# A change to a kernel

A Trainium2 kernel in raw Bass. Each change is traced through the code before it is run; then its result is given, and at the end why.

## The inputs

From the reference program:

~~~python
D_MODEL = 1024
BATCH = 1
SEQ = 256
DEPTH = 1
NSA_WIDTH = D_MODEL // 2
POOL_WIDTH = D_MODEL // 4
SGU_WIDTH = D_MODEL // 4
MIX_WIDTH = NSA_WIDTH + POOL_WIDTH + SGU_WIDTH
NSA_HEADS = 8
NSA_KV_GROUPS = 2
HEADS_PER_GROUP = NSA_HEADS // NSA_KV_GROUPS
HEAD_DIM = NSA_WIDTH // NSA_HEADS
KV_WIDTH = NSA_KV_GROUPS * HEAD_DIM
GATE_WIDTH = NSA_HEADS * 3
CMP_STRIDE = 16
CMP_LEN = 2 * CMP_STRIDE
CMP_HIDDEN = 2 * HEAD_DIM
SEL_BLOCK = 64
SEL_TOPK = 16
N_LOCAL_SEL = 2
SEL_RATIO = SEL_BLOCK // CMP_STRIDE
SEL_AGG = (1.0, 2.0, 2.0, 2.0, 1.0)
FORCE_SCORE = 1e9
WINDOW = 512
Q_BLOCK = 128
REL_BUCKETS = 32
REL_MAX_DIST = 1024
POOL_WINDOWS = (2, 4, 8, 16)
POOL_GROUPS = len(POOL_WINDOWS)
POOL_CH = POOL_WIDTH // POOL_GROUPS
SGU_GROUPS = 4
SGU_CH = SGU_WIDTH // SGU_GROUPS
SGU_CHUNK = 128
IN_WIDTHS = (NSA_WIDTH, KV_WIDTH, KV_WIDTH, KV_WIDTH, KV_WIDTH, KV_WIDTH, KV_WIDTH,
             GATE_WIDTH, POOL_WIDTH, SGU_WIDTH, SGU_WIDTH)
MEM_LEN = 256
def setup_inputs(seed=0):
    out = dict(first_inputs(seed))
    for name, value in second_inputs(seed + 1).items():
        if name != "x":
            out[name + "_2"] = value
    return out
def setup_inputs(seed=0):
    import zlib
    import numpy as np
    out = dict(_drawn_inputs(seed))
    spreads = {}
    factors = {'cmp_b1': 8.0,
     'cmp_b2': 8.0,
     'sgu_norm_b': 8.0,
     'conv_b': 6.794,
     'norm_mix_2': 5.807,
     'gdn_norm_2': 8.0,
     'dsa_q_norm_2': 8.0,
     'dsa_k_norm_2': 8.0,
     'conv_dw_b_2': 8.0,
     'conv_ln_g_2': 64.0,
     'conv_ln_b_2': 43.938,
     'norm_mem_2': 8.0,
     'norm_cross_2': 8.0,
     'xa_q_norm_2': 8.0,
     'xa_k_norm_2': 8.0,
     'norm_mlp_2': 15.185}
    for name, (base, spread) in spreads.items():
        noise = np.random.default_rng([zlib.crc32(name.encode()), seed]).standard_normal(out[name].shape)
        drawn = base * np.exp(spread * noise) if base else spread * noise
        out[name] = __import__('jax').numpy.asarray(drawn.astype(out[name].dtype))
    for name, factor in factors.items():
        out[name] = (out[name] * factor).astype(out[name].dtype)
    return out
~~~

## The kernel

This version passes the check below. Parts that the changes do not touch are left out, as marked.

~~~python
from contextlib import ExitStack
import numpy as np
import concourse.bass as bass
from concourse import mybir
F32 = mybir.dt.float32
F32R = mybir.dt.float32r
ALU = mybir.AluOpType
ACT = mybir.ActivationFunctionType
AX = mybir.AxisListType.X
P = 128
SEQ = 256
TT = SEQ // P
D = 1024
# ... lines 14 to 18 left out
GROUPS = 2
HG = HEADS // GROUPS
HEAD_ORDER = tuple(g * HG + i for i in range(HG) for g in range(GROUPS))
DK = 64
# ... lines 23 to 33 left out
GDN_HEADS = 4
CHUNK = 64
NCHUNK = SEQ // CHUNK
# ... lines 37 to 40 left out
XA_HEADS = 4
# ... lines 42 to 51 left out
def columns(spec):
    at, out = 0, {}
    for name, width in spec:
        out[name] = (at, at + width)
        at += width
    return out, at
# ... lines 58 to 65 left out
CON, NCON = columns([
    ("ident", 128), ("neg_half", 8), ("eps", 8), ("root_scale", 1), ("root_bias", 1), ("pick_col", 16),
# ... lines 68 to 74 left out
def shape_constants():
# ... lines 76 to 81 left out
    same = row // CHUNK == col // CHUNK
    put("ident", np.eye(P))
# ... lines 84 to 100 left out
    put("chunk_keep", np.tile((t % CHUNK != 0).astype(np.float32), (4, 1)))
# ... lines 102 to 114 left out
SPLIT_PRODUCTS = ("mk", "mv", "out", "mq", "wo", "up", "down", "qkv", "z", "out2", "xq", "xwo", "m1", "m2")
# ... lines 116 to 124 left out
def plan():
    tiles = []
# ... lines 127 to 129 left out
    tiles.extend((n,) for n in ("q0", "q1", "bias_row", "kcvc", "kskw", "vsvw", "gates", "pool", "u", "v", "cmp_h", "cmp_kv"))
# ... lines 131 to 146 left out
    tiles.extend((n,) for n in ("ug0", "ug1", "cq", "ck", "abw", "ab", "dq", "dqi", "dk"))
    tiles.append(("qkv", 0))
# ... lines 149 to 152 left out
    norm("mem2")
    tiles.extend((("xk", 0), ("row_sum", "l")))
    tiles.extend(("dl", t, par) for t in range(TT) for par in range(2))
    tiles.extend((("ln_var",), ("xk", 1)))
    tiles.extend(("row_all", "l", i) for i in range(4))
    tiles.extend((("cols",), ("dr", 0), ("dr", 1), ("br", 0), ("br", 1), ("row_sum", "xk")))
    tiles.extend((n, t) for n in ("kA", "vA", "kk", "qk") for t in range(TT))
    tiles.extend(("dpT", t, par) for t in range(TT) for par in range(2))
    tiles.append(("do",))
    tiles.extend(("row_all", "xk", i) for i in range(2))
    for level in range(LEVELS):
        for kind in ("y", "d", "dT"):
            if kind == "y" or level and (kind, level) != ("d", LEVELS - 1):
                tiles.extend((kind, level, t) for t in range(TT))
    tiles.extend((n, t) for n in ("gu", "gw") for t in range(TT))
# ... lines 168 to 176 stand in the diff
    tiles.extend(("xs", t, hp) for t in range(TT) for hp in range(2))
    tiles.extend(("xpT", t, hp) for t in range(TT) for hp in range(2))
    tiles.extend(("xo", c) for c in range(2))
    norm("mlp")
    tiles.extend(("m1", j) for j in range(MLP_UNITS))
    units = ["q0", "q1", "kcvc", "kskw", "vsvw", "gates", "pool", "u", "v", "cmp_w1k", "cmp_w1v"]
    for product in ("mk", "mv", "out", "mq", "wo"):
        units += [(product, c) for c in (MIX_ORDER if product == "out" else range(4))]
    for j in range(FFN_PAIRS + DOWN_LAG):
        if j < FFN_PAIRS:
            units.append(("up", j))
        if j >= DOWN_LAG and j % 2 == 1:
            units.append(("down", (j - DOWN_LAG) // 2))
    units += ["ug0", "ug1", "cq", "ck", "ab"] + [("qkv", i) for i in range(6)] + [("z", 0), ("z", 1)]
    units += [("xk", 0), ("xk", 1), ("xv", 0), ("xv", 1)] + [("out2", i) for i in MIX_ORDER]
    units += [("xq", 0), ("xq", 1), ("xwo", 0), ("xwo", 1)]
    for j in range(MLP_UNITS + MLP_LAG):
        if j < MLP_UNITS:
            units.append(("m1", j))
        if j >= MLP_LAG:
            units.append(("m2", j - MLP_LAG))
    fills = []
    for product in ("mv", "o", "out", "wo", "down", "xv", "out2", "xwo", "m2"):
        fills += [(product, i) for i in range(2 if product in ("o", "xv") else 4)]
    return tiles, units, fills
def block_kernel(nc, a, out):
    ctx = ExitStack()
    with ctx:
        def sb(name, shape):
            return ctx.enter_context(nc.sbuf_tensor(name, shape, F32))
        def sem(name):
            return ctx.enter_context(nc.semaphore(name))
# ... lines 209 to 219 left out
        with nc.sbuf_tensor("arena", [P, ARENA], F32) as arena:
# ... lines 221 to 227 left out
        bias_rows_dram = nc.dram_tensor("bias_rows_scratch", [HEADS, DIST_COLS], F32, kind="Internal").ap()
# ... lines 229 to 232 left out
        def cut(at, *shape):
            n = int(np.prod(shape))
            assert at + n <= ARENA
            v = arena[:, at:at + n]
            if len(shape) == 1:
                return v
            names = "abcd"[:len(shape)]
            return v.rearrange(f"p ({' '.join(names)}) -> p {' '.join(names)}", **dict(zip(names, shape)))
        def cut_split(at, *shape):
            n = int(np.prod(shape))
            assert at >= SPLIT_AT and at + n <= ARENA
            names = "abcd"[:len(shape)]
            return split[:, at - SPLIT_AT:at - SPLIT_AT + n].rearrange(
# ... lines 246 to 249 left out
        ident = conc("ident")
        gains = parc("gains").rearrange("p (s k) -> p s k", k=KD)
        tiles, units, fills = plan()
# ... lines 253 to 255 left out
        tile_full = sem("tile_full")
# ... lines 257 to 267 left out
        def reader(name):
            return tile_read[TILE[name] % NB]
        def acc(name):
            return accs[FILL[name] % 4]
        def acc_filled(name):
            return acc_full, FILL[name] + 1
# ... lines 274 to 302 left out
        last_down = SPLIT[("down", FFN_PAIRS // 2 - 1)]
# ... lines 304 to 353 left out
        row_roots = {tag: sem(f"row_roots_{tag}") for tag in ("l", "xk", "o")}
        scaled_o = sem("gdn_o_scaled")
        level_masked = sem("level_masked")
        first_invT = sem("first_invT_ready")
        xq_squares = sem("xq_squares_ready")
        mem2_in = sem("mem2_in")
        tap3 = sem("gdn_last_tap")
        silu_done = sem("gdn_silu_done")
        idx_sum = sem("index_scores_summed")
        idx_causal = sem("index_scores_causal")
        picked = sem("topk_picked")
        dmask_ready = sem("dsa_mask_ready")
        d_max = sem("dsa_neg_max")
        d_exp = sem("dsa_exp_done")
        d_weighed = sem("dsa_probs_weighed")
        softplus_ln = sem("softplus_ln_ready")
# ... lines 370 to 375 stand in the diff
        kb_ready = sem("kb_ready")
        qe_ready = sem("qe_ready")
        v_news = sem("v_new_ready")
        conv_out = sem("conv31_done")
        conv_out_low = sem("conv31_first_half_done")
        conv_sq_ready = sem("ln_squares_ready")
        conv_norm = sem("ln_normed")
        conv_mix = sem("conv_mix_ready")
        x_max = sem("cross_neg_max")
        x_weighed = sem("cross_probs_weighed")
        relu_sq = sem("mlp_squared")
        relu_high = sem("mlp_square_high")
        mix_tail = sem("mix_tail_ready")
        qT = cut(0, 4, SEQ)
        toeplitz = cut(1024, HEADS, SEQ)
# ... lines 391 to 433 left out
        phases = ((SPLIT_INPUTS, (None, 20480, 8704)), (("mk", "mv"), (None, 20480)),
                  (("out", "mq", "wo", "up", "down"), (None, 20480, 12288, 8192)),
                  (SPLIT_INPUTS_2 + ("qkv", "z"), (None, 20480)),
                  (("out2", "xq", "xwo", "m1", "m2"), (None, 12352, 20480, 8192)))
        for kinds, slots in phases:
            phase_units = [u for u in split_units if (u if isinstance(u, str) else u[0]) in kinds]
            for i, u in enumerate(phase_units):
                at = slots[i % len(slots)]
                slot_of_unit[u] = extra_slot.rearrange("p (s n) -> p s n", s=2) if at is None else cut_split(at, 2, 2048)
                overlapping = [v for v, where in in_slot.items() if where == at or None not in (where, at)
                               and abs(where - at) < 4096]
                held_before[u] = max(overlapping, key=split_units.index) if overlapping else None
                in_slot[u] = at
# ... lines 447 to 458 left out
        ab_cols = small[:, 0:TT * 8].rearrange("p (t n) -> p t n", t=TT)
        top8 = cut(3976, TT, 8)
        dsoft = cut(19704, TT, 2, DSA_HEADS)
        idx_score = [cut(4096 + 256 * t, P * (t + 1)) for t in range(TT)]
        dmask = [cut(4608 + 256 * t, P * (t + 1)) for t in range(TT)]
        relu_l = [[cut(5120 + 1024 * t + 512 * par, 2, P * (t + 1)) for par in range(2)] for t in range(TT)]
        dprobs = [cut(at, DSA_HEADS, P * (t + 1)) for t, at in enumerate((19720, 25600))]
        dprobsT = [cut(4096, 2, TT, SEQ), cut(20480, 2, TT, SEQ)]
        gate_s = cut(10240, 2, SEQ)
        y_pad = cut(10752, 2, CONV_TAPS - 1 + SEQ)
        conv_y = cut(11328, 2, SEQ)
        conv_sq = cut(11840, 2, SEQ)
        conv_term = [cut(9216 + SEQ * i, SEQ) for i in range(2)]
        qkv = cut(12352, 12, SEQ)
        zT = cut(16448, GDN_HEADS, SEQ)
        gate_rows = cut(15424, 4, SEQ)
        row_tmp = cut(17472, 2, SEQ)
        gate_cols = cut(18496, TT, 4, GDN_HEADS)
        state = cut(18528, GDN_HEADS, P)
        v_new = cut(19040, GDN_HEADS, P)
        a_rate = cut(19552, 1)
        kbT = cut(20480, GDN_HEADS, SEQ)
        qeT = cut(21504, GDN_HEADS, SEQ)
        exp_decay = cut(22528, GDN_HEADS, SEQ)
        xkT = cut(24576, XA_HEADS, SEQ)
        xv = post_gain[:, :].rearrange("p (s n) -> p s n", s=TT)
        AT, qkT, inv, invT, Y, bke, kdec, bv, u_n, wT = [
            [cut(1024 * i + 512 * t, GDN_HEADS, P) for t in range(TT)] for i in range(10)]
        l2_sq = cut(20480, 8, SEQ)
        AT_level = [[cut(at + 512 * t, GDN_HEADS, P) for t in range(TT)] for at in (9216, 8192)]
        oT = cut(2048, GDN_HEADS, SEQ)
        o_sq = cut(0, GDN_HEADS, SEQ)
        xqT = cut(0, XA_HEADS, SEQ)
        xq_sq = cut(1024, XA_HEADS, SEQ)
        xprobs = [cut(2048 + 1024 * t, XA_HEADS, SEQ) for t in range(TT)]
        xprobsT = cut(16448, XA_HEADS, TT, SEQ)
        xsoft = cut(18496, TT, 2, XA_HEADS)
# ... lines 496 to 502 left out
        root_rows = cut(17984, 2, SEQ)
        ROWS = {"l": (qkv[:, 0:8, :], l2_sq, 8, conc("root_scale")[0:8, :], conc("root_bias")[0:8, :], root_rows[0:8, 0, :]),
                "xk": (xkT, mixT[:, 0:4, :], 4, 1.0 / P, eps_col(EPS)[0:4, :], root_rows[0:4, 1, :]),
                "o": (oT, o_sq, 4, 1.0 / P, eps_col(EPS)[0:4, :], root_rows[0:4, 0, :])}
# ... lines 507 to 510 left out
        hT_free = {"mix": None, "memkv": full(("v",)), "mem": acc_filled(("mv", 3)), "ffn": full(("mq", 3))}
        hT_free.update({"mix2": full(("up", FFN_PAIRS - 1)), "mem2": full(("z", 1)), "cross": acc_filled(("xv", 1)),
# ... lines 513 to 524 left out
        for u in units:
# ... lines 526 to 528 left out
            if last_unit[product] == u:
                LAST_OF_UNIT[u] = acc_filled((product, 1 if product == "xv" else 3))
# ... lines 531 to 542 left out
        def source(u):
            at = {"q0": 0, "q1": 256, "kcvc": 512, "kskw": 768, "vsvw": 1024, "gates": 1280, "pool": 1304,
                  "u": 1560, "v": 1816}
            if u in at:
                n = 24 if u == "gates" else 256
                return (KD, n), cols(w_in, at[u], n)
# ... lines 549 to 554 left out
            kind, i = u
            wide = {"mk": "w_mk", "mq": "w_mq"}
            tall = {"mv": "w_mv", "out": "w_out", "wo": "w_mo", "down": "w_down"}
            if kind in wide:
                return (KD, 256), cols(a[wide[kind]].rearrange("(k p) c -> p k c", p=P), 256 * i, 256)
            if kind in tall:
                return (2, D), rows(a[tall[kind]], i)
            if kind == "up":
                return (KD, 256), cols(w_up, 256 * i, 256)
            if kind == "qkv":
                return (KD, 256), cols(w_in2, 256 * i, 256)
            if kind == "z":
                return (KD, 256), cols(w_in2, 1536 + 256 * i, 256)
            if kind == "xk":
                return (KD, 256), cols(xa_wkv, 256 * i, 256)
            if kind == "xv":
                return (4, 512), xa_wkv[:, 4 * i:4 * i + 4, 512:1024]
            if kind == "xq":
                return (KD, 256), cols(a["xa_wq"].rearrange("(k p) c -> p k c", p=P), 256 * i, 256)
            if kind == "m1":
                return (KD, 256), cols(a["mlp_w1"].rearrange("(k p) c -> p k c", p=P), 256 * i, 256)
            return (2, D), rows(a[{"out2": "w_out2", "xwo": "xa_wo", "m2": "mlp_w2"}[kind]], i)
# ... lines 577 to 604 left out
        def _(pool):
# ... lines 606 to 644 left out
            pool.wait_ge(consts_in, 16)
            link(pool.tensor_tensor(pool_s, pool_s, conc("inv_count").rearrange("p (c t) -> p c t", c=2), ALU.mult))
            pool.tensor_tensor(pool_d, pool_s, pool_a[:, :, 16:272], ALU.subtract).then_inc(pooled, 1)
            for t in range(TT):
                pool.wait_ge(sgu_stat, t + 1)
                link(pool.tensor_scalar(stat(("sgu", t), 1), stat(("sgu", t), 1), EPS, None, ALU.add))
                pool.tensor_tensor(stat(("sgu", t), 1), stat(("sgu", t), 1), conc("neg_half")[:, 0:1],
                                   ALU.pow).then_inc(sgu_rstd, 1)
            load_post_gain(0)
            for name in STATS:
                if name[0] in ("mem2", "cross", "mlp"):
                    continue
                if name[0] not in ("mix", "sgu"):
                    rstd(name, name[0].endswith("_post"))
                if name in (("mem", 1), ("ffn", 1)):
# ... lines 660 to 665 stand in the diff
            def conv_taps(first, end):
                for w in range(first, end):
                    term = conv_term[w % 2]
                    link(pool.tensor_scalar(term, y_pad[:, 1, w:w + SEQ], dw[:, 1, w:w + 1], None, ALU.mult))
                    ins = pool.tensor_tensor(conv_y[:, 1, :], conv_y[:, 1, :], term, ALU.add)
                    if w == CONV_TAPS - 1:
                        ins.then_inc(conv_out, 1)
                    else:
                        link(ins)
            def causal_index(t):
                pool.wait_ge(idx_sum, t + 1)
                pool.affine_select(out=idx_score[t], in_=idx_score[t], compare_op=ALU.is_ge, fill=FUTURE, base=P * t,
                                   pattern=[[-1, P * (t + 1)]], channel_multiplier=1).then_inc(idx_causal, 1)
            conv_taps(1, 18)
            causal_index(0)
# ... lines 681 to 689 left out
            for t in range(TT):
                pool.wait_ge(gamma_exp, t + 1)
                for h in range(GDN_HEADS):
                    pool.tensor_tensor(inv[t][:, h, :], Y[t][:, h, :], conc("tri_strict"), ALU.mult)
                for h in range(GDN_HEADS):
# ... lines 695 to 697 left out
            for level in range(LEVELS):
# ... lines 699 to 702 left out
                for t in range(TT):
                    pool.wait_ge(*(full(("y", level - 2, t)) if level >= 2 else drained(("kk", t))))
                    pool.tensor_tensor(AT_level[level % 2][t], AT[t], masks[:, level, :].unsqueeze(1).broadcast_to(
                        [P, GDN_HEADS, P]), ALU.mult).then_inc(level_masked, 1)
# ... lines 707 to 710 left out
        def _(act):
# ... lines 712 to 776 left out
            for kv in range(2):
                ins = act.activation(cmp_hT[:, kv, 0:30], bank(("cmp_h",))[:, 32 * kv:32 * kv + 30],
                                     ACT.Gelu_apprx_tanh, bias=b1[:, kv:kv + 1])
# ... lines 780 to 805 left out
            for t in range(TT):
                for half in range(2):
                    f = ("mv", 2 * t + half)
                    act.wait_ge(*acc_filled(f))
# ... lines 810 to 815 left out
            for i in range(2):
                act.wait_ge(*acc_filled(("o", i)))
# ... lines 818 to 823 left out
            def post_squares(product, stage):
                for t in range(TT):
                    act.wait_ge(*acc_filled((product, 2 * t + 1)))
# ... lines 827 to 880 left out
            post_squares("down", "down_post")
# ... lines 882 to 892 left out
                act.activation(sq, src, ACT.Sqrt, scale=scale, bias=eps_col(bias)).then_inc(reader(name), 1)
            act.wait_ge(*full(("normT", "mix2", 1, 1)))
            act.dma_start(xn[:, :, :], a["mem2"].rearrange("(t p) d -> p t d", p=P)).then_inc(mem2_in, 16)
            high_parts(upto("cq"))
            drain(("ug1",), gate_s, halves(("ug1",)), ACT.Sigmoid).then_inc(reader(("ug1",)), 1)
            act.wait_ge(mem2_in, 16)
            for t in range(TT):
                square(("mem2", t), [xn[:, t, :]])
            high_parts(upto("ck"))
            drain(("cq",), cqT, halves(("cq",))).then_inc(reader(("cq",)), 1)
            high_parts(upto(("qkv", 0)))
            drain(("ck",), ckvT, bank(("ck",))[:, 0:SEQ])
            act.activation(kidxT, bank(("ck",))[:, SEQ:512], ACT.Copy).then_inc(reader(("ck",)), 1)
            high_parts(upto(("qkv", 1)))
            name = ("abw",)
# ... lines 908 to 913 stand in the diff
            link(act.activation(row_tmp[0:4, 1, :], row_tmp[0:4, 0, :], ACT.Abs))
            link(act.activation(row_tmp[0:4, 1, :], row_tmp[0:4, 1, :], ACT.Exp, scale=-1.0))
            act.activation(a_rate[0:4, :], parc("a_log")[0:4, :], ACT.Exp)
            act.activation(row_tmp[0:4, 1, :], row_tmp[0:4, 1, :], ACT.Ln, bias=1.0).then_inc(softplus_ln, 1)
            drain(("dq",), dqT, halves(("dq",))).then_inc(reader(("dq",)), 1)
            drain(("dqi",), dqiT, halves(("dqi",))).then_inc(reader(("dqi",)), 1)
            drain(("dk",), dkT, bank(("dk",))[:, 0:SEQ])
            act.activation(dv, bank(("dk",))[:, SEQ:SEQ + P].rearrange("p (t d) -> p t d", t=TT), ACT.Copy
                           ).then_inc(reader(("dk",)), 1)
            act.wait_ge(*drained(("dk",)))
            across_squares("dq")
            across_squares("dk")
            gconv = parc("gdn_conv").rearrange("p (c w) -> p c w", w=4)
            def gdn_last_tap(i):
                name = ("qkv", i)
# ... lines 929 to 947 left out
            link(act.activation(row_tmp[0:4, 0, :], gate_rows[0:4, 3, :], ACT.Exp))
            act.activation(gate_rows[0:4, 2, :], gate_rows[0:4, 2, :], ACT.Exp).then_inc(decay_exp, 1)
# ... lines 950 to 961 left out
            def row_square(tag):
                raw, sq, n = ROWS[tag][:3]
# ... lines 964 to 966 left out
            def row_root(tag):
                _, _, n, scale, bias, roots = ROWS[tag]
                name = ("row_sum", tag)
                drain(name, roots, bank(name)[0:n, 0:SEQ], ACT.Sqrt, scale=scale, bias=bias).then_inc(reader(name), 1)
            act.wait_ge(silu_done, 6)
            row_square("l")
            drain(("xk", 0), xkT[:, 0:2, :], halves(("xk", 0))).then_inc(reader(("xk", 0)), 1)
# ... lines 974 to 989 left out
            drain(("xk", 1), xkT[:, 2:4, :], halves(("xk", 1))).then_inc(reader(("xk", 1)), 1)
            act.wait_ge(*drained(("xk", 1)))
            row_square("xk")
# ... lines 993 to 999 left out
            row_root("xk")
# ... lines 1001 to 1006 left out
            for level in range(1, LEVELS):
                for t in range(TT):
                    name = ("y", level, t)
                    drain(name, Y[t], bank(name)[:, :].rearrange("p (h d) -> p h d", h=GDN_HEADS)).then_inc(reader(name), 1)
            for t in range(TT):
                drain(("gu", t), u_n[t], bank(("gu", t))[:, :].rearrange("p (h d) -> p h d", h=GDN_HEADS)
                      ).then_inc(reader(("gu", t)), 1)
            for t in range(TT):
                drain(("gw", t), wT[t], bank(("gw", t))[:, :].rearrange("p (h d) -> p h d", h=GDN_HEADS)
                      ).then_inc(reader(("gw", t)), 1)
            high_parts(upto(("out2", MIX_ORDER[0])))
            for n in range(NCHUNK):
                name = ("go", n)
                drain(name, oT[:, :, CHUNK * n:CHUNK * n + CHUNK],
                      bank(name)[:, 0:4 * CHUNK].rearrange("p (h i) -> p h i", h=GDN_HEADS)).then_inc(reader(name), 1)
            act.wait_ge(*drained(("go", NCHUNK - 1)))
# ... lines 1023 to 1025 left out
            for t in range(TT):
                act.wait_ge(*acc_filled(("xv", t)))
# ... lines 1028 to 1077 left out
        def _(dve):
# ... lines 1079 to 1087 left out
            def drain_norm(stage):
# ... lines 1089 to 1092 left out
                def low_rows(t, half):
                    high, low = act_s[stage]
                    at = slice(4 * half, 4 * half + 4), slice(P * t, P * t + P)
                    dve.wait_ge(*high_there(("rows", stage, t, half)))
                    dve.tensor_tensor(low[:, *at], hT[:, *at], high[:, *at], ALU.subtract).then_inc(acts_low, 1)
                for t, half in pieces:
                    name = ("normT", stage, t, half)
                    dve.wait_ge(*full(name))
                    g = gains[:, GAIN[stage], 4 * half:4 * half + 4].unsqueeze(2).broadcast_to([P, 4, P])
# ... lines 1102 to 1126 left out
            for kv in range(2):
                for g in range(GROUPS):
                    v = pairs[:, kv, g, :].rearrange("p (c j e) -> p j c e", j=8, e=2)
                    for hi in range(2):
                        ins = dve.tensor_tensor(blocks[:, kv, 8 * hi:8 * hi + 8, g, :], v[:, :, hi:hi + NCMP, 0],
                                                pos[:, kv, 8 * hi:8 * hi + 8].unsqueeze(2).broadcast_to([P, 8, NCMP]), ALU.add)
# ... lines 1133 to 1191 left out
            dve.tensor_tensor(mixT[:, 4:6, :], bank(name)[:, :].rearrange("p (c t) -> p c t", c=2),
                              parc("pool_scale").unsqueeze(2).broadcast_to([P, 2, SEQ]), ALU.mult).then_inc(reader(name), 1)
            name = ("sgu_out",)
            dve.wait_ge(*full(name))
            for c in range(2):
                ins = dve.tensor_tensor(mixT[:, 6 + c, :].rearrange("p (t i) -> p t i", t=TT),
                                        bank(name)[:, SEQ * c:SEQ * c + SEQ].rearrange("p (t i) -> p t i", t=TT),
                                        parc("sgu_bias")[:, P * c:P * c + P].unsqueeze(1).broadcast_to([P, TT, P]), ALU.add)
# ... lines 1200 to 1205 left out
            for t in range(TT):
# ... lines 1207 to 1211 left out
                dve.tensor_tensor(cmp_p[:, t, :, 0:NCMP], cmp_p[:, t, :, 0:NCMP],
                                  den[:, :, 0:1].broadcast_to([P, HEADS, NCMP]), ALU.mult).then_inc(weighed, 1)
                for h in range(HEADS):
                    dve.tensor_tensor(probs[t][h], probs[t][h],
                                      den[:, h, 1:3].unsqueeze(2).broadcast_to([P, 2, P * (t + 1)]), ALU.mult
# ... lines 1217 to 1225 left out
            for h in range(HEADS):
# ... lines 1227 to 1230 left out
                elif h == 6:
                    dve.wait_ge(*acc_filled(("o", 0)))
# ... lines 1233 to 1270 left out
            for t in range(TT):
                for hp in range(2):
# ... lines 1273 to 1275 left out
                    dve.tensor_tensor(mprobs[t][:, 2 * hp:2 * hp + 2, :], mprobs[t][:, 2 * hp:2 * hp + 2, :],
                                      den.unsqueeze(2).broadcast_to([P, 2, SEQ]), ALU.mult).then_inc(weighed, 1)
# ... lines 1278 to 1303 left out
            def gate_times_value(j):
                dve.wait_ge(gate_act, j + 1)
                if j >= 4:
                    dve.wait_ge(unit_spent, SPENT[("down", (j - 4) // 2)])
# ... lines 1308 to 1318 left out
            post_norm("down", "down_post", 3)
# ... lines 1320 to 1376 left out
            dec, last_less = gate_rows[0:4, 3, :], gate_rows[0:4, 2, :]
# ... lines 1378 to 1381 left out
            def by_chunk(v):
                return v.rearrange("p (n i) -> p n i", n=NCHUNK)
            dve.tensor_tensor(by_chunk(last_less), by_chunk(dec)[:, :, CHUNK - 1:CHUNK].broadcast_to([4, NCHUNK, CHUNK]),
# ... lines 1385 to 1428 left out
            dve.tensor_tensor(gate_rows[0:4, 1, :], gate_rows[0:4, 0, :], u_row, ALU.mult).then_inc(rows_ready, 1)
            drain_norm("mem2")
            def row_inverse(tag):
                roots = ROWS[tag][5]
                dve.wait_ge(*drained(("row_sum", tag)))
                dve.reciprocal(roots, roots).then_inc(row_roots[tag], 1)
# ... lines 1435 to 1448 left out
            for t in range(TT):
# ... lines 1450 to 1452 left out
                dve.tensor_tensor(dprobs[t], dprobs[t], den.unsqueeze(2).broadcast_to([P, DSA_HEADS, P * (t + 1)]),
# ... lines 1454 to 1461 left out
            dve.tensor_tensor(conv_y, conv_y, conv_sq[:, 0:1, :].broadcast_to([P, 2, SEQ]), ALU.mult).then_inc(conv_norm, 1)
# ... lines 1463 to 1484 left out
            dve.tensor_tensor(qeT, qT2, exp_decay, ALU.mult).then_inc(qe_ready, 1)
            row_inverse("xk")
            def heads(name):
                return bank(name)[:, :].rearrange("p (h d) -> p h d", h=GDN_HEADS)
            def col(t, kind):
                return gate_cols[:, t, kind, :].unsqueeze(2).broadcast_to([P, GDN_HEADS, P])
            for t in range(TT):
                name = ("kA", t)
                dve.wait_ge(*full(name))
                dve.tensor_tensor(bke[t], heads(name), col(t, 1), ALU.mult)
                dve.tensor_tensor(kdec[t], heads(name), col(t, 2), ALU.mult).then_inc(reader(name), 1)
            for t in range(TT):
                name = ("vA", t)
                dve.wait_ge(*full(name))
                dve.tensor_tensor(bv[t], heads(name), col(t, 0), ALU.mult).then_inc(reader(name), 1)
            for kind, dst, decay in (("kk", AT, inv), ("qk", qkT, Y)):
                for t in range(TT):
                    name = (kind, t)
                    dve.wait_ge(*full(name))
                    dve.wait_ge(gamma_ready, t + 1)
                    dve.tensor_tensor(dst[t], heads(name), decay[t], ALU.mult).then_inc(reader(name), 1)
# ... lines 1506 to 1515 left out
            for i in range(2):
                name = ("row_all", "xk", i)
# ... lines 1518 to 1521 left out
            eye = ident.unsqueeze(1).broadcast_to([P, GDN_HEADS, P])
            for t in range(TT):
# ... lines 1524 to 1528 left out
                dve.scalar_tensor_tensor(out=inv[t], in0=heads(name), scalar=-1.0, in1=eye, op0=ALU.mult,
                                         op1=ALU.add).then_inc(reader(name), 1)
            for level in range(1, LEVELS):
                for kind, dst in (("d", inv), ("dT", invT)):
                    if (kind, level) == ("d", LEVELS - 1):
                        continue
                    for t in range(TT):
                        name = (kind, level, t)
                        dve.wait_ge(*full(name))
                        dve.scalar_tensor_tensor(out=dst[t], in0=heads(name), scalar=-1.0, in1=dst[t],
                                                 op0=ALU.mult, op1=ALU.add).then_inc(reader(name), 1)
            for n in range(NCHUNK):
                t, r = n // 2, slice(CHUNK * (n % 2), CHUNK * (n % 2) + CHUNK)
                if n == 0:
                    dve.wait_ge(*drained(("gu", 0)))
                    dve.tensor_copy(v_new[r, :, :], u_n[t][r, :, :]).then_inc(v_news, 1)
                else:
                    name = ("ws", n)
                    dve.wait_ge(*full(name))
                    dve.wait_ge(*drained(("gu", t)))
                    dve.scalar_tensor_tensor(out=v_new[r, :, :], in0=heads(name)[r, :, :], scalar=-1.0, in1=u_n[t][r, :, :],
                                             op0=ALU.mult, op1=ALU.add).then_inc(reader(name), 1)
                if n < NCHUNK - 1:
                    name = ("kv", n)
                    dve.wait_ge(*full(name))
                    if n == 0:
                        dve.tensor_copy(state, heads(name)).then_inc(reader(name), 1)
                    else:
                        for h in range(GDN_HEADS):
                            at = CHUNK * n + CHUNK - 1
                            ins = dve.scalar_tensor_tensor(out=state[:, h, :], in0=state[:, h, :],
                                                           scalar=exp_decay[:, h, at:at + 1], in1=heads(name)[:, h, :],
                                                           op0=ALU.mult, op1=ALU.add)
                        ins.then_inc(reader(name), 1)
            low_parts(upto(("out2", MIX_ORDER[0])))
            dve.wait_ge(row_squares, 3)
            dve.wait_ge(*drained(("go", NCHUNK - 1)))
            dve.scalar_tensor_tensor(out=zT, in0=oT, scalar=parc("gdn_norm"), in1=zT, op0=ALU.mult, op1=ALU.mult
                                     ).then_inc(scaled_o, 1)
            row_inverse("o")
            low_parts(upto(("out2", MIX_ORDER[1])))
            for c in MIX_ORDER[:2]:
                low_mix("out2", c, mixT[:, 2 * c:2 * c + 2, :]).then_inc(acts_low, 1)
            dve.wait_ge(scaled_o, 1)
            for i in range(2):
                name = ("row_all", "o", i)
                dve.wait_ge(*full(name))
                dve.tensor_tensor(mixT[:, 2 * i:2 * i + 2, :], zT[:, 2 * i:2 * i + 2, :],
                                  bank(name)[:, :].rearrange("p (c t) -> p c t", c=2), ALU.mult).then_inc(reader(name), 1)
# ... lines 1578 to 1580 left out
            def add_product(product):
                for t in range(TT):
                    for half in range(2):
                        f = (product, 2 * t + half)
                        c = slice(512 * half, 512 * half + 512)
                        dve.wait_ge(*acc_filled(f))
# ... lines 1587 to 1601 left out
            for t in range(TT):
                for hp in range(2):
# ... lines 1604 to 1606 left out
                    dve.tensor_tensor(xprobs[t][:, 2 * hp:2 * hp + 2, :], xprobs[t][:, 2 * hp:2 * hp + 2, :],
                                      den.unsqueeze(2).broadcast_to([P, 2, SEQ]), ALU.mult).then_inc(x_weighed, 1)
# ... lines 1609 to 1632 left out
        def _(pe):
            def open_tile(name):
                i = TILE[name]
                if i >= NB:
                    pe.wait_ge(tile_read[i % NB], i // NB)
                return banks[i % NB]
            def keep_clock_up(ps, steps):
                for _ in range(steps):
                    pe.matmul(ps[:, :], ident, con[:, 0:512], start=True, stop=True)
            def norm_T(stage, first):
                if stage in WARM_BEFORE:
                    keep_clock_up(open_tile(("normT", stage, 0, 0)), WARM_BEFORE[stage])
                for t in range(TT):
                    pe.wait_ge(normed, first + t + 1)
                    for half in range(2):
                        ps = open_tile(("normT", stage, t, half))
                        for k in range(4):
                            c = P * (4 * half + k)
                            ins = pe.transpose(ps[:, P * k:P * k + P], xn[:, t, c:c + P], ident)
# ... lines 1652 to 1763 left out
            for kv, u in enumerate(("cmp_w1k", "cmp_w1v")):
                pe.wait_ge(*loaded(u))
                w = weights(u, CMP_PAIRS, P)
                for j in range(CMP_PAIRS):
                    ins = pe.matmul(ps[:, 32 * kv:32 * kv + 30], w[:, j, :],
                                    blocks[:, kv, j, :, :].rearrange("p g c -> p (g c)"),
# ... lines 1770 to 1810 left out
            for h in range(4):
                for t in range(TT):
                    at = SEQ * (h // 2) + P * t
                    ins = pe.matmul(ps[64 * (h % 2):64 * (h % 2) + 64, at:at + P], v_n[:, t, 64 * h:64 * h + 64],
# ... lines 1815 to 1826 left out
            for t in range(TT):
                pe.wait_ge(weighed, 1 + t * (HEADS + 1))
                ps = open_tile(("cmp_pT", t))
                for g in range(GROUPS):
                    ins = pe.transpose(ps[:, P * g:P * g + P],
                                       cmp_p[:, t, HG * g:HG * g + HG, :].rearrange("p h c -> p (h c)"), ident)
                ins.then_inc(tile_full, 1)
            def probs_T(h):
                for t in range(TT):
                    pe.wait_ge(weighed, 1 + t * (HEADS + 1) + h + 1)
                    ps = open_tile(("pT", t, h))
                    for j in range(2):
                        for s in range(t + 1):
                            at = P * (j * (t + 1) + s)
                            ins = pe.transpose(ps[:, at:at + P], probs[t][h][:, j, P * s:P * s + P], ident)
# ... lines 1842 to 1892 left out
            for t in range(TT):
                for hp in range(2):
                    pe.wait_ge(weighed, TT * (HEADS + 1) + 2 * t + hp + 1)
                    ps = open_tile(("mpT", t, hp))
                    for j in range(2):
                        for s in range(TT):
                            at = P * (2 * j + s)
                            ins = pe.transpose(ps[:, at:at + P], mprobs[t][:, 2 * hp + j, P * s:P * s + P], ident)
# ... lines 1901 to 1915 left out
            open_product("down")
            for j in range(FFN_PAIRS + DOWN_LAG):
# ... lines 1918 to 1922 left out
                if j >= DOWN_LAG and j % 2 == 1:
                    i = (j - DOWN_LAG) // 2
                    pe.wait_ge(gated, 2 * i + 2)
                    if i == FFN_PAIRS // 2 - 1:
                        split_last_units([("down", i)], False,
                                         lambda n, p, kk, t: prod_s[(2 * i + kk) % 4][:, p, P * t:P * t + P])
                    else:
                        split_product_unit(("down", i), i == 0, False,
# ... lines 1931 to 1955 left out
            for n in range(2):
                for t in range(TT):
                    at = SEQ * n + P * t
                    ins = pe.transpose(ps[0:4, at:at + P], ab_cols[:, t, 4 * n:4 * n + 4], ident)
# ... lines 1960 to 1984 left out
                    ps = open_tile(("il", t, par))
                    pe.wait_ge(*drained(("dqi",)))
                    n = P * (t + 1)
                    r = slice(DK * par, DK * par + DK)
                    for j in range(2):
                        ins = pe.matmul(ps[:, n * j:n * j + n], dqiT[r, j, P * t:P * t + P], kidxT[r, 0:n],
                                        start=True, stop=True)
                    ins.then_inc(tile_full, 1)
            for i in range(1, 6):
                split_pair(("qkv", i), "mix2")
            split_pair(("z", 0), "mix2")
            pe.wait_ge(conv_out_low, 1)
            pe.wait_ge(conv_out, 1)
            ps = open_tile(("ln_mean",))
            for c in range(2):
# ... lines 2000 to 2007 stand in the diff
                ps = open_tile(("row_sum", tag))
                for h in range(n):
                    lo = 8 - h
# ... lines 2011 to 2021 stand in the diff
            pair_of_chunks(("xk", 0), ("xk", 0))
            row_sum("l")
            pe.wait_ge(across_done, ACROSS["dk"] + 1)
            for t in range(TT):
                for par in range(2):
                    ps = open_tile(("dl", t, par))
                    n = P * (t + 1)
                    r = slice(DK * par, DK * par + DK)
                    for j in range(2):
                        ins = pe.matmul(ps[:, n * j:n * j + n], dqT[r, j, P * t:P * t + P], dkT[r, 0:n],
                                        start=True, stop=True)
                    ins.then_inc(tile_full, 1)
            pe.wait_ge(conv_sq_ready, 1)
            ps = open_tile(("ln_var",))
            for c in range(2):
                ins = pe.matmul(ps[:, 0:SEQ], conc("ones"), conv_sq[:, c, :], start=(c == 0), stop=(c == 1))
            ins.then_inc(tile_full, 1)
            pair_of_chunks(("xk", 1), ("xk", 1))
            for i in range(4):
                row_all("l", i)
            pe.wait_ge(rows_ready, 1)
            ps = open_tile(("cols",))
            for t in range(TT):
                for kind in range(4):
                    at = 16 * t + 4 * kind
                    ins = pe.transpose(ps[:, at:at + 4], gate_rows[0:4, kind, P * t:P * t + P], ident[0:4, 0:4])
            ins.then_inc(tile_full, 1)
            for tag, kind in (("dr", 3), ("br", 0)):
# ... lines 2050 to 2056 stand in the diff
            qT2, kT2, vT2 = qkv[:, 0:4, :], qkv[:, 4:8, :], qkv[:, 8:12, :]
            for i in range(4):
                pe.wait_ge(*drained(("row_all", "l", i)))
            for tag, src in (("kA", kT2), ("vA", vT2)):
                for t in range(TT):
                    ps = open_tile((tag, t))
                    for h in range(GDN_HEADS):
                        ins = pe.transpose(ps[:, P * h:P * h + P], src[:, h, P * t:P * t + P], ident)
                    ins.then_inc(tile_full, 1)
            pe.wait_ge(*drained(("br", 1)))
            for tag, moving in (("kk", kbT), ("qk", qT2)):
                for t in range(TT):
                    ps = open_tile((tag, t))
                    for h in range(GDN_HEADS):
                        ins = pe.matmul(ps[:, P * h:P * h + P], kT2[:, h, P * t:P * t + P], moving[:, h, P * t:P * t + P],
                                        start=True, stop=True)
                    ins.then_inc(tile_full, 1)
            def four(name, lhs, rhs):
                ps = open_tile(name)
                for h in range(GDN_HEADS):
                    ins = pe.matmul(ps[:, P * h:P * h + P], lhs(h), rhs(h), start=True, stop=True)
                ins.then_inc(tile_full, 1)
            for t in range(TT):
                pe.wait_ge(d_weighed, t + 1)
                for par in range(2):
                    ps = open_tile(("dpT", t, par))
                    for j in range(2):
                        for s in range(t + 1):
                            at = P * (j * (t + 1) + s)
                            ins = pe.transpose(ps[:, at:at + P], dprobs[t][:, 2 * j + par, P * s:P * s + P], ident)
# ... lines 2087 to 2097 left out
            for i in range(2):
                row_all("xk", i)
# ... lines 2100 to 2113 left out
            for level in range(LEVELS):
                for t in range(TT):
# ... lines 2116 to 2118 left out
                    four(("y", level, t), lambda h: AT_level[level % 2][t][:, h, :],
                         lambda h: inv[t][:, h, :] if level else ident)
# ... lines 2121 to 2133 left out
            cross_values(1)
            for t in range(TT):
                pe.wait_ge(*drained(("dT", LEVELS - 1, t)))
                four(("gu", t), lambda h: invT[t][:, h, :], lambda h: bv[t][:, h, :])
            for t in range(TT):
                four(("gw", t), lambda h: bke[t][:, h, :], lambda h: invT[t][:, h, :])
            pe.wait_ge(qe_ready, 1)
            for t in range(TT):
                pe.wait_ge(*drained(("gw", t)))
                pe.wait_ge(*drained(("qk", t)))
            for n in range(NCHUNK):
                t, lo = n // 2, CHUNK * (n % 2)
                r = slice(lo, lo + CHUNK)
                if n:
                    cross_values(1)
                    pe.wait_ge(*drained(("kv", n - 1)))
                    ps = open_tile(("ws", n))
                    for h in range(GDN_HEADS):
                        ins = pe.matmul(ps[r, P * h:P * h + P], wT[t][:, h, r], state[:, h, :], start=True, stop=True)
                    ins.then_inc(tile_full, 1)
                    cross_values(1)
# ... lines 2155 to 2160 stand in the diff
                    if n:
# ... lines 2162 to 2172 stand in the diff
            for i in range(2):
                row_all("o", i)
            split_product("out2", MIX_ORDER)
            norm_T("cross", 12)
            drained_norm("cross")
            pair_of_chunks(("xq", 0), ("xq", 0))
            rows_split("cross")
            split_pair(("xq", 1), "cross")
            ps = open_tile(("xq_sums",))
            pe.wait_ge(xq_squares, 2)
            for t in range(TT):
                for h in range(XA_HEADS):
                    at = XA_HEADS * t + h
                    ins = pe.matmul(ps[:, at:at + 1], xq_sq[:, h, P * t:P * t + P], conc("ones")[:, 0:1], start=True, stop=True)
            ins.then_inc(tile_full, 1)
            for i in range(2):
                pe.wait_ge(*drained(("xq", i)))
            for i in range(2):
                pe.wait_ge(*drained(("row_all", "xk", i)))
# ... lines 2192 to 2199 left out
            for t in range(TT):
                for hp in range(2):
                    pe.wait_ge(x_weighed, 2 * t + hp + 1)
                    ps = open_tile(("xpT", t, hp))
                    for j in range(2):
                        for s in range(TT):
                            at = P * (2 * j + s)
                            ins = pe.transpose(ps[:, at:at + P], xprobs[t][:, 2 * hp + j, P * s:P * s + P], ident)
# ... lines 2208 to 2250 left out
def small_parameters(i):
# ... lines 2252 to 2261 left out
    both["cmp_b2v"] = np.broadcast_to(np.tile(a("cmp_b2")[0, 1], GROUPS), (P, P))
# ... lines 2263 to 2266 left out
    both["sgu_g"] = np.broadcast_to(a("sgu_norm_g")[0], (P, 256))
    both["sgu_b"] = np.broadcast_to(a("sgu_norm_b")[0], (P, 256))
# ... lines 2269 to 2288 left out
def kernel(**inputs):
# ... lines 2290 to 2294 left out
    kv = w_in[:, 768:1280].reshape(D, 2, 2, GROUPS * DK).transpose(0, 2, 1, 3).reshape(D, 512)
# ... lines 2296 to 2298 left out
    arrays = {
        "x": i["x"][0], "mem": i["mem"][0], "params": small_parameters(i), "consts": shape_constants(),
        "hots": bucket_one_hots(), "w_in": np.concatenate([q, w_in[:, 512:768], kv, w_in[:, 1280:]], 1), "cmp_w1": i["cmp_w1"][0].reshape(2, CMP_LEN * DK, P),
# ... lines 2302 to 2309 left out
    for n, v in arrays.items():
        v = np.ascontiguousarray(v)
        feed[f"in_{n}"] = v
        args[n] = nc.dram_tensor(f"in_{n}", v.shape, mybir.dt.from_np(v.dtype), kind="ExternalInput").ap()
    out = nc.dram_tensor("out_x", (SEQ, D), F32, kind="ExternalOutput").ap()
# ... lines 2315 to 2317 left out
~~~

## The check

Each version is built for the chip and then run in the instruction-level simulator with its race detector on. The run must end, and the outputs must be finite and agree with the reference within bounds. A version can fail by a data race, a semaphore race, a deadlock, NaN or inf, wrong values, a read of memory that it has not written, or a refusal by the build. The simulator fills memory that was never written with NaN and refuses most reads of bytes that still belong to an earlier tile. The race detector takes semaphore waits and drains, with what follows from them, as order. Queue order serves between TensorE's matmuls and transposes, except in the row-tile case below; on another engine it does not order a compute instruction's write after an earlier compute instruction's read, whatever the distance. It also counts as data races, when nothing orders them, two engines on one PSUM bank and 32-partition quadrant, reads included; two matmuls from different row tiles of one tiling mode into one bank and quadrant; and two Pool instructions in which different Q7 cores both read or both write the same 16 partitions, the cores being counted from each operand's start partition. A wait on an engine's compute instruction covers its earlier compute instructions. Most reads of SBUF or PSUM bytes last written under another tensor's name are refused, padding included.

## Change 1, to the kernel above

~~~diff
--- before.py
+++ after.py
@@ -168,9 +168,9 @@
     for n in range(NCHUNK):
         if n:
             tiles.append(("ws", n))
-        tiles.append(("go", n))
         if n < NCHUNK - 1:
             tiles.append(("kv", n))
+        tiles.append(("go", n))
     tiles.extend((("row_sum", "o"), ("row_all", "o", 0), ("row_all", "o", 1)))
     norm("cross")
     tiles.extend((("xq", 0), ("xq", 1), ("xq_sums",)))
@@ -370,6 +370,7 @@
         decay_sum = sem("decay_summed")
         decay_exp = sem("decay_exps_ready")
         rows_ready = sem("gate_rows_ready")
+        rows_cleared = sem("row_tiles_cleared")
         gamma_diff = sem("gamma_exponents")
         gamma_exp = sem("gamma_exp_done")
         gamma_ready = sem("gammas_masked")
@@ -660,6 +661,9 @@
                     load_post_gain(1 if name[0] == "mem" else 2)
             for t in range(TT):
                 rstd(("mem2", t), False)
+            pool.wait_ge(*acc_filled(("down", 3)))
+            pool.memset(gate_rows, 0.0)
+            pool.memset(root_rows, 0.0).then_inc(rows_cleared, 1)
             dw = parc("conv_dw").rearrange("p (c w) -> p c w", c=2)
             pool.wait_ge(*drained(("ug0",)))
             link(pool.tensor_scalar(conv_y[:, 1, :], y_pad[:, 1, 0:SEQ], dw[:, 1, 0:1], parc("dw_b")[:, 1:2], ALU.mult, ALU.add))
@@ -908,6 +912,7 @@
             abw = bank(name)[:, 0:24].rearrange("p (t n) -> p t n", t=TT)
             drain(name, ab_cols, abw[:, :, 0:8])
             act.activation(w_idx, abw[:, :, 8:12], ACT.Copy, scale=1.0 / 16).then_inc(reader(name), 1)
+            act.wait_ge(rows_cleared, 1)
             drain(("ab",), row_tmp[0:4, 0, :], bank(("ab",))[0:4, 0:SEQ], ACT.Identity, bias=parc("dt_bias")[0:4, :])
             act.activation(gate_rows[0:4, 0, :], bank(("ab",))[0:4, SEQ:512], ACT.Sigmoid).then_inc(reader(("ab",)), 1)
             act.wait_ge(*drained(("ab",)))
@@ -2000,8 +2005,8 @@
                 ins = pe.matmul(ps[:, 0:SEQ], conc("ones"), conv_y[:, c, :], start=(c == 0), stop=(c == 1))
             ins.then_inc(tile_full, 1)
             split_pair(("z", 1), "mix2")
-            def pick_row(n, h):
-                return ident[0:n, h:h + 1].broadcast_to([n, P])
+            def pick_row(h):
+                return ident[:, h:h + 1].broadcast_to([P, P])
             def row_sum(tag):
                 sq, n = ROWS[tag][1:3]
                 pe.wait_ge(row_squares, ("l", "xk", "o").index(tag) + 1)
@@ -2011,11 +2016,10 @@
                     ins = pe.matmul(ps[0:n, 0:SEQ], conc("pick_col")[:, lo:lo + n], sq[:, h, :], start=(h == 0), stop=(h == n - 1))
                 ins.then_inc(tile_full, 1)
             def row_all(tag, i):
-                n, roots = ROWS[tag][2], ROWS[tag][5]
                 pe.wait_ge(row_roots[tag], 1)
                 ps = open_tile(("row_all", tag, i))
                 for j in range(2):
-                    ins = pe.matmul(ps[:, SEQ * j:SEQ * j + SEQ], pick_row(n, 2 * i + j), roots, start=True, stop=True)
+                    ins = pe.matmul(ps[:, SEQ * j:SEQ * j + SEQ], pick_row(2 * i + j), root_rows[:, int(tag == "xk"), :], start=True, stop=True)
                 ins.then_inc(tile_full, 1)
             norm_T("mem2", 10)
             drained_norm("mem2")
@@ -2050,7 +2054,7 @@
                 for i in range(2):
                     ps = open_tile((tag, i))
                     for j in range(2):
-                        ins = pe.matmul(ps[:, SEQ * j:SEQ * j + SEQ], pick_row(4, 2 * i + j), gate_rows[0:4, kind, :],
+                        ins = pe.matmul(ps[:, SEQ * j:SEQ * j + SEQ], pick_row(2 * i + j), gate_rows[:, kind, :],
                                         start=True, stop=True)
                     ins.then_inc(tile_full, 1)
             row_sum("xk")
@@ -2155,6 +2159,11 @@
                     pe.wait_ge(*drained(("ws", n)))
                 else:
                     pe.wait_ge(v_news, 1)
+                if n < NCHUNK - 1:
+                    ps = open_tile(("kv", n))
+                    for h in range(GDN_HEADS):
+                        ins = pe.matmul(ps[:, P * h:P * h + P], kdec[t][r, h, :], v_new[r, h, :], start=True, stop=True)
+                    ins.then_inc(tile_full, 1)
                 ps = open_tile(("go", n))
                 for h in range(GDN_HEADS):
                     o = ps[:, CHUNK * h:CHUNK * h + CHUNK]
@@ -2162,11 +2171,6 @@
                         pe.matmul(o, state[:, h, :], qeT[:, h, CHUNK * n:CHUNK * n + CHUNK], start=True, stop=False)
                     ins = pe.matmul(o, v_new[r, h, :], qkT[t][r, h, r], start=(n == 0), stop=True)
                 ins.then_inc(tile_full, 1)
-                if n < NCHUNK - 1:
-                    ps = open_tile(("kv", n))
-                    for h in range(GDN_HEADS):
-                        ins = pe.matmul(ps[:, P * h:P * h + P], kdec[t][r, h, :], v_new[r, h, :], start=True, stop=True)
-                    ins.then_inc(tile_full, 1)
             cross_values(1)
             row_sum("o")
             cross_values(2)
~~~

### Trace

1. The hunks, in order.
 - `plan()`: for each chunk n, `("kv", n)` now precedes `("go", n)`. Tile indices shift, and so do banks (`TILE[name] % NB`) and `tile_read` semaphores.
 - New semaphore `rows_cleared`.
 - Pool: after the `mem2` rstd loop, a wait on `acc_filled(("down", 3))`, then memsets of `gate_rows` and `root_rows`, the second incrementing `rows_cleared`.
 - ACT: `act.wait_ge(rows_cleared, 1)` before the drain of `("ab",)`.
 - PE: `pick_row` takes 128 partitions of `ident`. `row_all` reads `root_rows[:, 0 or 1, :]`.
 - PE: the `dr`/`br` matmuls read `gate_rows[:, kind, :]` on 128 partitions.
 - PE: the `kv` matmuls move ahead of the `go` matmuls in the chunk loop.

2. Tile order against PE order. The plan gives kv0, go0, ws1, kv1, go1, ws2, kv2, go2, ws3, go3. The PE loop now issues kv0, go0, ws1, kv1, go1, ws2, kv2, go2, ws3, go3. These agree, so a count on `tile_full` still names the right tile. For n = 3 no kv exists in either list. The names moved are drained by the same engines as before: `kv` by DVE, `go` by ACT.

3. The memsets: bytes and extents. `gate_rows` is floats 15424 to 16448, `root_rows` 17984 to 18496. `qkv` ends at 12352 + 3072 = 15424, `zT` runs 16448 to 17472, `row_tmp` 17472 to 17984, and `gate_cols` starts at 18496. None overlaps either cleared range. The earlier weight slot at 12288 runs to 16384 and does overlap `gate_rows`. Its phase is `out, mq, wo, up, down`, whose products are issued by PE no later than the last down product. The wait on `acc_filled(("down", 3))` covers those PE reads, because matmuls complete in program order. Other FFN buffers in this range are defined in omitted lines.

4. Could the memset erase a row that ACT or DVE has already written? ACT writes `gate_rows[0:4, 0, :]` after `act.wait_ge(rows_cleared, 1)`. The `root_rows` writers are `row_root` drains, later on ACT. The DVE operations on `dec` and `last_less` belong to the decay computation that follows the ACT gate results; their leading waits are omitted. The printed ACT side closes its own part: the wait stands before both the `ab` drain and the sigmoid. Both memsets start at partition 0 and touch different bytes, so Q7 core assignment causes no conflict between them.

5. Does the new wait form a cycle? Pool must pass the `mem2` rstd, which needs ACT's `square(("mem2", t), ...)`. ACT issues those squares before `drain(("cq",)...)`, which itself precedes the new wait. The final down product precedes the second block's inputs on PE. No printed cycle appears: ACT waits for Pool, and Pool waits only for ACT work already issued and for the old product.

6. Are the 128-partition matmuls right? For `l`, i runs 0 to 3 and h = 0 to 7. `ident[:, h:h+1]` is one only on partition h, so the product picks row h and multiplies the others by zero. Partitions 8 to 127 hold zeros from the memset. For `xk` the index is 1, which matches `root_rows[0:4, 1, :]`. For `o` the index is 0; partitions 4 to 7 still hold finite inverse roots from `l`, multiplied by zero. `gate_rows` kinds 3 and 0 have zeros below row 4. The operands are [128, 128] and [128, 256] into half a bank, which is legal for TensorE. Same tensor name `arena`, so no padding or foreign-name read arises.

7. Now the chunk loop, beginning with `v_new`. At n = 0 DVE writes `v_new[0:64]` and increments `v_news`; PE waits for it, then issues kv0 and go0. At n = 1 DVE writes `v_new[64:128]`, other rows than go0 reads. At n = 2 DVE writes rows 0 to 63 again after `full(("ws", 2))`. PE issued go0 and go1 before ws2, so their reads are complete. `v_new` closes. kv1 and go1 both sit behind `drained(("ws", 1))`.

8. What about `state`? At n = 0 DVE does `dve.tensor_copy(state, heads(name))` after `full(("kv", 0))`. go0 skips the `if n:` matmul and never reads `state`, so the first trip is clean. ws1 waits for `drained(("kv", 0))` and reads the new state properly.

9. n = 1. PE order is ws1, wait for `drained(("ws", 1))`, four kv1 matmuls whose last increments `tile_full`, then `open_tile(("go", 1))`, then for each head `pe.matmul(o, state[:, h, :], qeT[...], start=True, stop=False)`. DVE, after draining ws1, waits on `full(("kv", 1))` and then runs four `scalar_tensor_tensor` writes with `out=state[:, h, :]`. Before the change, kv1 came after go1 on PE, so kv1 being full implied that go1 had finished reading `state`. Now the index of kv1 is one below that of go1. The kv1 increment is met while go1 is still to run.

10. Does anything else hold DVE back? Its waits in this trip are `full(("ws", 1))`, `drained(("gu", 0))` and `full(("kv", 1))`. All concern work before go1. Does anything hold go1 until DVE has finished? That would not restore correctness, since go1 needs the state before the update. `open_tile(("go", 1))` waits only for an older tenant of its bank; kv1 is the immediately preceding tile. The next wait tying PE to this update is `drained(("kv", 1))` before ws2, issued after go1. So the PE reads and the DVE writes of floats 18528 to 19040 are unordered. The same pair recurs at n = 2 with kv2 and go2; n = 3 has no update.

11. Consequence. A DVE write meets a PE read of the same SBUF bytes on different engines, with no semaphore path either way. On a schedule where DVE wins, chunk 1's output would also use the advanced state and be wrong. The Trainium skill's overview says engines run in parallel and order only through semaphores, and that unsynchronised access to the same memory is a hazard. The race detector judges the missing order itself, so timing does not hide it.

12. Remaining places. ACT's `go` drains wait for their own tile. The final `drained(("go", NCHUNK - 1))` uses on ACT and DVE still name the last tile of the loop. The load waits for `out2` are in omitted lines and carry no finding.

13. Weighing. The row-clearing part holds in every printed line. The swap of kv and go removes the only order between go n's read of `state` and DVE's update, for n = 1 and n = 2, on every schedule. Wrong values are possible from the same cause but rank behind it. The forecast is a data race on `state`, first at n = 1.

Verdict before the run: it fails with a data race (chance of passing: 3 in 100).

### Result

The version failed with a data race.

~~~text
RaceCondition: Single-core race (core 0)
WRITE(arena) without proper synchronization with prior op READ(arena) which is PE instruction #3495, but this WRITE is only synchronized with PE instructions through #3494.
Prior Instruction I-7177 :  PE Matmult wait:S[tile_read1]>=53 out=[dt.float32@work1_set:[[512, 128], [1, 64]]] in=[dt.float32@arena_set+21568:[[26624, 128], [1, 64]], dt.float32@arena_set+18528:[[26624, 128], [1, 128]]] start_tensor_calc=True stop_tensor_calc=False tile_size=(128, 128) tile_position=(0, 0) 
Current Instruction I-2867 : DVE TensorScalarPtr wait:S[tile_full]>=213 out=[dt.float32@arena_set+18528:[[26624, 128], [1, 128]]] in=[dt.float32@arena_set+18528:[[26624, 128], [1, 128]], dt.float32@arena_set+22655:[[26624, 128], [1, 1]], dt.float32@work0_set:[[512, 128], [1, 128]]] op0=AluOpType.mult reverse0=False op1=AluOpType.add reverse1=False apply_transpose=False is_tensor_scalar_addr=False is_scalar_tensor_tensor=True is_tensor_tensor_scan=False negate_second_output=False 
~~~

## Trying a fix

Step 9 found it. I-7177 (PE #3495, `tile_read1` at 53) is head 0's `state` matmul of go1, at `arena` 18528. I-2867 is DVE's update there, whose `tile_full` wait at 213, kv1, covers PE only through #3494. DVE needs go n's count; n = 2 likewise.

~~~diff
--- before.py
+++ after.py
@@ -1560,4 +1560,5 @@
                         dve.tensor_copy(state, heads(name)).then_inc(reader(name), 1)
                     else:
+                        dve.wait_ge(*full(("go", n)))
                         for h in range(GDN_HEADS):
                             at = CHUNK * n + CHUNK - 1
~~~

The last matmul of go n raises `tile_full` after all its reads of `state`, so the wait orders both faulty updates while kv stays ahead of go. A cycle is the new risk: by the printed counts kv1 is tile 212 and go1 tile 213, whose bank last held kv0; go2 reuses kv1's bank. Both were drained in earlier trips. A fault in the later `row_all("o", i)` reads could still be hidden, but their operands look finite and ordered. Chance of passing: 91 in 100.

The patched version passed the check.

The run confirms that the added wait on `full(("go", n))` closes the race and that no cycle or later fault shows; the patched version was not run on a chip. The patch cures the fault. It gives up the overlap of DVE's update with go n for n = 1 and n = 2, part of what the reorder offered, while `kv` stays first on PE and `go` 0 may still overlap the first copy. The memsets and row picks passed alongside it, and no run tested them alone.

## Why change 1 failed

The rule comes from the message and the stated check: a write on another engine than the earlier read needs semaphore order after that read, directly or through other waits. Before the change `kv` followed `go` on PE, so `full(("kv", n))` gave that cover without naming `go`. A chip could be harmed too: the Trainium skill's architecture page calls unsynchronised access to the same memory a real hazard, so `go` could read the advanced state (not run).

The trace in hindsight. The forecast was right, and steps 9 and 10 decided it. Steps 3, 4 and 5 rested partly on left-out lines: the FFN buffers, the DVE waits on the gate rows, and the waits inside the `mem2` rstd. Step 4 names only the `row_root` drains as writers of `root_rows`; DVE's `dve.reciprocal(roots, roots)` writes them too, but it waits for those drains, so it also comes after the memsets. Step 10 also passed over `cross_values`, whose body is left out, but the message settles that nothing ordered the pair. The patched version keeps the memsets, the full-partition row picks and the new tile order, and it passes, which settles the doubts of steps 3 to 5 for the simulator. Wrong values, ranked second in step 13, share this cause, and the check found none in the patched version.

To carry over. When a producer's matmuls are moved ahead of another PE read, list what the consumer of the moved tile overwrites after its wait, and check whether that wait had also covered the read now issued later.
